# A change to a kernel

A Trainium2 kernel in raw Bass. Each change is traced through the code before it is run; then its result is given, and at the end why.

## The inputs

From the reference program:

~~~python
D_MODEL = 1024
BATCH = 1
SEQ = 2048
DEPTH = 1
DEC_BATCH = 8
DEC_SEQ = 4
PAST_LEN = 2048
PAGE_SIZE = 128
HEAD_DIM = 64
ATT_WIDTH = D_MODEL // 2
ATT_HEADS = ATT_WIDTH // HEAD_DIM
SSM_WIDTH = D_MODEL - ATT_WIDTH
SSM_CH = 16
SSM_GROUPS = SSM_WIDTH // SSM_CH
SSM_STATE = 64
DILATIONS = ((128, 1), (512, 4), (2048, 16))
MAX_SPAN = max(w for w, _ in DILATIONS)
Q_BLOCK = 128
FFN_HIDDEN = -(-8 * D_MODEL // (3 * 256)) * 256
N_MOD = 6
EPS = 1e-6
kernel_name = 'hymba_s5_longnet_decode_step'
~~~

The reference program's inputs, by name, type and shape:

~~~text
x_prompt: float32 [1, 2048, 1024]
x_sample: float32 [8, 4, 1024]
cache_k: float32 [1, 8, 2048, 8, 64]
cache_v: float32 [1, 8, 2048, 8, 64]
state_ssm_re: float32 [1, 8, 32, 64]
state_ssm_im: float32 [1, 8, 32, 64]
c_prompt: float32 [1, 1024]
c_sample: float32 [8, 1024]
norm1_g: float32 [1, 1024]
norm2_g: float32 [1, 1024]
w_ada: float32 [1, 1024, 6144]
b_ada: float32 [1, 6144]
w_in: float32 [1, 1024, 2048]
q_gain: float32 [1, 64]
k_gain: float32 [1, 64]
ssm_a_re: float32 [1, 32, 64]
ssm_a_im: float32 [1, 32, 64]
ssm_log_dt: float32 [1, 32]
ssm_b_re: float32 [1, 32, 64, 16]
ssm_b_im: float32 [1, 32, 64, 16]
ssm_c_re: float32 [1, 32, 16, 64]
ssm_c_im: float32 [1, 32, 16, 64]
ssm_d: float32 [1, 512]
w_glu: float32 [1, 512, 512]
attn_out_g: float32 [1, 512]
ssm_out_g: float32 [1, 512]
w_out: float32 [1, 1024, 1024]
w_gate: float32 [1, 1024, 2816]
w_up: float32 [1, 1024, 2816]
w_down: float32 [1, 2816, 1024]
~~~

## The kernel

This version passes the check below. Parts that the changes do not touch are left out, as marked.

~~~python
import concourse.bass as bass
from concourse import mybir
from contextlib import ExitStack
import math
F32 = mybir.dt.float32
F32R = mybir.dt.float32r
ALU = mybir.AluOpType
ACT = mybir.ActivationFunctionType
AX = mybir.AxisListType
D = 1024
SEQ = 2048
NB, TS = 8, 4
NS = NB * TS
ROWS = SEQ + NS
HEADS, HD = 8, 64
AW = HEADS * HD
SW = D - AW
GROUPS, CH, ST = 32, 16, 64
PAST = 2048
FF = 2816
NMOD = 6
EPS = 1e-6
KT = D // 128
class Steps:
    def __init__(self, eng, sem, base=0):
        self.eng, self.sem, self.base, self.n = eng, sem, base, 0
# ... lines 27 to 29 left out
    def wait(self):
        self.eng.wait_ge(self.sem, self.base + self.n)
# ... lines 32 to 34 left out
class Pool_:
    def __init__(self, nc, ctx, suffix=""):
        self.nc, self.ctx, self.suffix, self.nums = nc, ctx, suffix, []
        ctx.callback(self.clear)
    def sb(self, name, shape, dt=F32):
        return self.ctx.enter_context(self.nc.sbuf_tensor(name + self.suffix, shape, dt))
    def ps(self, name, shape):
        return self.ctx.enter_context(self.nc.psum_tensor(name + self.suffix, shape, F32))
    def sem(self, name):
        handle = self.ctx.enter_context(self.nc.semaphore(name + self.suffix))
        self.nums.append(handle.num)
        return handle
# ... lines 47 to 59 left out
    def sem2(self, name):
        return [self.sem(f"{name}{p}") for p in range(2)]
class Turn:
    def __init__(self, add, i=None, mult=0):
        self.add, self.i, self.mult = add, i, mult
    def __add__(self, k):
        return Turn(self.add + k, self.i, self.mult)
    def times(self, num, den=1):
        c = self.add // den * num
        return c if self.i is None else self.i * (self.mult // den * num) + c
    @property
    def idx(self):
        return self.times(1)
    def slot(self, n):
        return self.add % n
def run_steps(eng, step, sections, mult):
    for first, end, looped in sections:
        if looped:
            with eng.Fori(0, (end - first) // mult) as i:
                for j in range(mult):
                    step(Turn(first + j, i, mult))
        else:
            for n in range(first, end):
                step(Turn(n))
def lookahead(eng, ahead, behind, tiles, sections):
    ahead(Turn(0))
    def step(n):
        if n.i is not None or n.add + 1 < tiles:
            ahead(n + 1)
        behind(n)
    run_steps(eng, step, sections, 2)
def wait(eng, sem, value):
    if not isinstance(value, int) or value > 0:
        eng.wait_ge(sem, value)
# ... lines 94 to 107 left out
        P = Pool_(nc, ctx)
# ... lines 109 to 168 left out
def load_modulation(sp, t, dst, which, sem, sample):
    if not sample:
        sp.dma_start(dst, t["mod"][0:1, which * D:(which + 1) * D].broadcast_to([128, D])).then_inc(sem, 16)
    else:
        m = t["mod"]
        src = bass.AP(m.tensor, (NMOD * D) + which * D, [[NMOD * D, NB], [0, TS], [1, D]])
        sp.dma_start(dst, src).then_inc(sem, 16)
def projection_stage(nc, t, const, w_in_sb, s_win):
    TILES = SEQ // 128 + 1
    SECTIONS = ((0, TILES - 3, True), (TILES - 3, TILES, False))
    with ExitStack() as ctx:
        P = Pool_(nc, ctx)
# ... lines 181 to 198 left out
        S = {n: P.sem2("p_" + n) for n in names}
# ... lines 200 to 312 left out
                dve.tensor_copy(hT[:, p, 4:8, 0:r], hT_ps[:, 512:1024].rearrange("p (k n) -> p k n", n=128)[:, :, 0:r]).then_inc(S["hTd"][p], 1)
# ... lines 314 to 317 left out
            def step(n):
                r, p, i = rows_of(n), n.slot(2), n.times(1, 2)
                pool.wait_ge(S["qkn"][p], i + 1)
                v = qk[0:r, p].rearrange("p (j a d) -> p j a d", j=2, d=HD)
                g = gqk[0:r, :].rearrange("p (j d) -> p j d", j=2).unsqueeze(2).broadcast_to([r, 2, HEADS, HD])
                pool.tensor_tensor(v, v, g, ALU.mult).then_inc(S["qkg"][p], 1)
            run_steps(pool, step, SECTIONS, 2)
DILATIONS = ((2048, 16), (512, 4), (128, 1))
QB = 128
# ... lines 327 to 329 left out
def attention_stage(nc, t, const):
    BLOCKS = SEQ // QB
    STEPS = BLOCKS * len(DILATIONS)
# ... lines 333 to 354 left out
        P = Pool_(nc, ctx)
# ... lines 356 to 384 left out
            def store(n):
                pool.wait_ge(o_sb, n.times(1) + 1)
                pool.dma_start(rows(t["o"][n.add // BLOCKS], n), o[:, n.slot(2)].unsqueeze(1)).then_inc(o_stored[n.slot(2)], 16)
# ... lines 388 to 392 left out
            def step(n):
                p, r = n.slot(2), n.slot(4)
                wait(sp, kT_ps, n.times(1) - 1)
                sp.dma_start(q[:, p].unsqueeze(1), rows(t["q"], n)).then_inc(qk_loaded[p], 16)
                sp.dma_start(k[:, p].unsqueeze(1), rows(t["k_prompt"], n)).then_inc(qk_loaded[p], 16)
                wait(sp, pv_done, n.times(4) - 8)
                sp.dma_start(v[:, r].unsqueeze(1), rows(t["v_prompt"], n)).then_inc(v_loaded[r], 16)
# ... lines 400 to 419 left out
            def step(n):
                first, last = n.i is None and n.add == 0, n.i is None and n.add == STEPS - 1
                if not first:
                    probs_out(n + -1, 1)
                if not last:
                    keys_out(n + 1)
                if not first:
                    probs_out(n + -1, 3)
                exps(n, 0)
                exps(n, 1)
# ... lines 430 to 479 left out
            def step(n):
                first, last = n.i is None and n.add == 0, n.i is None and n.add == STEPS - 1
                for quad in range(2):
                    if not last:
                        (queries, keys)[quad](n + 1)
                    if not first:
                        probs(n + -1, 2 * quad)
                        probs(n + -1, 2 * quad + 1)
                    scores(n, quad)
                    if not first:
                        values(n + -1, 2 * quad)
                        values(n + -1, 2 * quad + 1)
# ... lines 492 to 530 left out
            def step(n):
                first, last = n.i is None and n.add == 0, n.i is None and n.add == STEPS - 1
                if not last:
                    queries_out(n + 1)
                for quad in range(2):
                    if not first:
                        probs_out(n + -1, 2 * quad)
                    maxima(n, quad)
                if not first:
                    outputs_out(n + -1)
# ... lines 541 to 545 left out
LC = 8
GB = 8
BLKS = GROUPS // GB
NCH = SEQ // LC
HALF = NCH // 128
# ... lines 551 to 555 left out
def bc(ap, shape):
    return ap.broadcast_to(shape)
def state_space_constants_stage(nc, t, const, keep):
    with ExitStack() as ctx:
        P = Pool_(nc, ctx)
# ... lines 561 to 710 left out
        def _(dve):
# ... lines 712 to 782 left out
            base = st.n
            with dve.Fori(0, BLKS) as i:
# ... lines 785 to 815 left out
                for g in range(GB):
                    last = dve.scalar_tensor_tensor(m_sb[:, g, :], const["ident"][:, :], dblk[:, g:g + 1], psM[:, g * 128:(g + 1) * 128],
# ... lines 818 to 822 left out
def state_space_stage(nc, t, const, keep):
    with ExitStack() as ctx:
        P = Pool_(nc, ctx)
# ... lines 826 to 835 left out
        G = P.sb("y_G", [128, 2, NCH])
# ... lines 837 to 857 left out
        up = t["u"][0:SEQ, :].rearrange("(h k s) c -> k h s c", h=HALF, s=LC)
# ... lines 859 to 863 left out
        def _(sp):
            def constants_in(n):
                sp.dma_start(zc[:, n.slot(2)].unsqueeze(1), t["zc"].rearrange("b p x -> p b x")[:, bass.ds(n.idx, 1), :]).then_inc(d_zc[n.slot(2)], 16)
            def step(n):
                cols = bass.ds(n.times(128), 128)
                wait(sp, yp, n.times(GB) - GB)
                constants_in(n)
                wait(sp, grouped, n.times(1))
                for h in range(HALF):
                    sp.dma_start(u[:, h], up[:, h, :, cols]).then_inc(d_u, 16)
                sp.dma_start(uS[:, TS:, :], us[:, :, cols]).then_inc(d_u, 16)
                wait(sp, uTp, n.times(1))
                for j, name in enumerate(("state_ssm_re", "state_ssm_im", "state_ssm_im", "state_ssm_re")):
                    for b in range(NB):
                        sp.dma_start(hin[b * GB:(b + 1) * GB, j, :], t[name][b, bass.ds(n.times(GB), GB), :]).then_inc(d_h, 16)
# ... lines 879 to 882 left out
        def _(pool):
            pool.memset(uSg[:, :, 0:TS, :], 0.0)
            pool.memset(H[:, :, :, 0:1], 0.0).then_inc(zeroed, 1)
            def step(n):
                tabs = zc[:, n.slot(2), Z_T:Z_COLS].rearrange("p (a g k) -> p a g k", a=2, g=GB)
                pool.wait_ge(d_zc[n.slot(2)], n.times(16, 2) + 16)
                for g in range(GB):
                    q, at = g % 2, n.times(GB) + g
# ... lines 891 to 894 left out
                    last = pool.tensor_tensor(fin[:, :, g:g + 1], tabs[:, :, g, NCH - 1:NCH],
# ... lines 896 to 902 left out
        def _(act):
            act.wait_ge(zeroed, 1)
            def step(n):
                cols = bass.ds(n.times(128), 128)
# ... lines 907 to 916 left out
                for g in range(GB):
                    act.wait_ge(yp, n.times(GB) + g + 1)
                    ps = ps_y[g % 2]
# ... lines 920 to 926 left out
                rows = bass.ds(n.times(GB), GB)
# ... lines 928 to 938 left out
        def _(pe):
            pe.wait_ge(zeroed, 1)
            def step(n):
# ... lines 942 to 946 left out
                ident = const["ident"]
# ... lines 948 to 961 left out
                def v(g):
                    at = n.times(GB) + g
# ... lines 964 to 967 left out
                def out(g):
                    at = n.times(GB) + g
                    ps = ps_y[g % 2]
# ... lines 971 to 999 left out
        def _(dve):
            def step(n):
# ... lines 1002 to 1024 left out
                for g in range(GB):
                    q, at = g % 2, n.times(GB) + g
# ... lines 1027 to 1041 left out
def sample_attention_stage(nc, t, const):
    TILES = 9
# ... lines 1044 to 1051 left out
    with ExitStack() as ctx:
        P = Pool_(nc, ctx)
# ... lines 1054 to 1069 left out
        ps_t = [P.ps(f"b_ps_t{x}", [128, 512]) for x in range(2)]
# ... lines 1071 to 1082 left out
                for name, new, dst, dstn, sem in (("cache_k", "k_new", kt, kn, d_k), ("cache_v", "v_new", vt, vn, d_v)):
# ... lines 1084 to 1101 left out
        def _(pool):
# ... lines 1103 to 1105 left out
            last = mask[:, 2 * TS * 128:TILES * 128]
            new = mask[:, TILES * 128:].rearrange("p (a k) -> p a k", a=3)
# ... lines 1108 to 1117 left out
        def _(pe):
            ident = const["ident"]
            def transposes(n):
                p = n.slot(2)
                pe.wait_ge(d_k[p], n.times(160, 2) + 160)
                for g in range(GT):
# ... lines 1124 to 1129 left out
                    for j in range(PAIRS):
                        cols = slice(j * 128, (j + 1) * 128)
# ... lines 1132 to 1144 left out
            def values(n):
# ... lines 1146 to 1157 left out
            def step(n):
                last = n.i is None and n.add == NB - 1
                if not last:
                    transposes(n + 1)
                values(n)
                if not last:
                    scores(n + 1)
                pe.wait_ge(omd, n.times(1) + 1)
                pe.matmul(ps_f[:, :], sel[:, :], om[:, :], start=True, stop=True).then_inc(fp, 1)
# ... lines 1167 to 1176 left out
            def step(n):
                act.wait_ge(shift, n.times(1) + 1)
                wait(act, rd, n.times(1))
                act.activation(pr[:, :], pr[:, :], ACT.Exp, scale=SCALE, bias=ntop[:, :], accum_out=den[:, :]).then_inc(exped, 1)
                if n.i is not None or n.add < NB - 1:
                    keys_out(n + 1)
                act.wait_ge(fo, n.times(1) + 1)
                act.dma_start(t["att_new"][bass.ds(n.times(TS), TS), :], out[:, :]).then_inc(d_o, 16)
# ... lines 1185 to 1236 left out
def mix_stage(nc, t, const):
    TILES = SEQ // 128 + 1
    SECTIONS = ((0, 1, False), (1, TILES - 4, True), (TILES - 4, TILES, False))
    KS = SW // 128
    NP = len(DILATIONS)
    with ExitStack() as ctx:
        P = Pool_(nc, ctx)
# ... lines 1244 to 1255 left out
        wd = P.sb("c_wd", [128, NP, HEADS])
# ... lines 1257 to 1259 left out
        ym = P.sb("c_ym", [128, SW])
        ss = P.sb("c_ss", [128, 3, 2])
        junk = P.sb("c_junk", [128, D])
        m = P.sb("c_m", [128, D])
        mT = P.sb("c_mT", [128, KT, 128])
# ... lines 1265 to 1271 stand in the diff
        ps_w = P.ps("c_ps_w", [128, D])
        ps_h = P.ps("c_ps_h", [128, D])
        d_w, d_g = P.sem("c_dw"), P.sem("c_dg")
        d_a, d_x, d_1, d_h = P.sem2("c_da"), P.sem2("c_dx"), P.sem2("c_d1"), const["h2_stored"]
        (ready, yTp, yTs, gap, expd, merged, oasq, glu, sig, ymd, roots, recips, md, mTp, mTa, mTd, wo, x1d, x1sq, r2, h2d, hTp, hTa, hTd,
         s_dve, s_mul, s_rec, s_fold) = (P.sem("c_" + v) for v in ("ready", "yTp", "yTs", "gap", "expd", "merged", "oasq", "glu_s", "sig", "ymd", "roots",
             "recips", "md", "mTp", "mTa", "mTd", "wo", "x1d", "x1sq", "r2", "h2d", "hTp", "hTa", "hTd", "s_dve", "s_mul", "s_rec", "s_fold"))
        block = ctx.enter_context(nc.Block())
        def wait_store(eng, n):
            p = n.slot(2)
            wait(eng, d_h[1 - p], n.times(16, 2) + (16 if p else 0))
        def exists(n):
            return n.i is not None or 0 <= n.add < TILES
        @block.sync
        def _(sp):
            def load_a(n):
                p, r = n.slot(2), rows_of(n)
                if is_sample(n):
                    sp.dma_start(ot[0:r, p, 0, 0:AW], t["att_new"]).then_inc(d_a[p], 16)
# ... lines 1291 to 1293 left out
            def load_x(n):
                p, r = n.slot(2), rows_of(n)
                sp.dma_start(x[0:r, p], t["x_sample"] if is_sample(n) else t["x_prompt"][tile_rows(n), :]).then_inc(d_x[p], 16)
            load_a(Turn(0))
            sp.dma_start(w_glu[:, :, :], t["w_glu"].rearrange("(k p) n -> p k n", p=128)).then_inc(d_w, 16)
            sp.dma_start(w_out[:, :, :], t["w_out"].rearrange("(k p) n -> p k n", p=128)).then_inc(d_g, 16)
            for k in range(KT):
                name, at = ("attn_out_g", k) if k < AW // 128 else ("ssm_out_g", k - AW // 128)
                sp.dma_start(gain[:, k:k + 1], t[name].rearrange("(n o) -> n o", o=1)[at * 128:(at + 1) * 128, :]).then_inc(d_g, 16)
            sp.dma_start(g2[:, :], t["norm2_g"].rearrange("(o n) -> o n", o=1).broadcast_to([128, D])).then_inc(d_g, 16)
# ... lines 1304 to 1312 left out
            def step(n):
                p, r = n.slot(2), rows_of(n)
                if exists(n + 3):
                    sp.wait_ge(ymd, n.times(1) + 2)
                    sp.wait_ge(merged, n.times(1) + 2)
                    load_a(n + 3)
                sp.wait_ge(x1d, n.times(1) + 1)
                if exists(n + 2):
                    load_x(n + 2)
                sp.dma_start(t["x1"][tile_rows(n), :], x1[0:r, p]).then_inc(d_1[p], 16)
            run_steps(sp, step, SECTIONS, 2)
            for p in range(2):
                sp.wait_ge(d_1[p], 16 * ((TILES + 1 - p) // 2))
        @block.gpsimd
        def _(pool):
            def store_h(n):
                r = rows_of(n)
# ... lines 1330 to 1336 stand in the diff
                pool.tensor_tensor(h2[0:r, :], h2[0:r, :], B2[0:r, j], ALU.add).then_inc(h2d, 1)
                if n.i is not None or n.add > 0:
                    store_h(n + -1)
            run_steps(pool, step, SECTIONS, 2)
            store_h(Turn(TILES - 1))
            for p in range(2):
                pool.wait_ge(d_h[p], 16 * ((TILES + 1 - p) // 2))
        @block.tensor
        def _(pe):
            ident = const["ident"]
            def gates(n):
                r, p = rows_of(n), n.slot(2)
                pe.wait_ge(d_a[p], n.times(32, 2) + 32)
                for k in range(KS):
                    mm = pe.transpose(ps_yT[:, k * 128:k * 128 + r], y[0:r, p, k * 128:(k + 1) * 128], ident[0:r, 0:r])
                mm.then_inc(yTp, 1)
                if n.i is None and n.add == 0:
                    pe.wait_ge(d_w, 16)
# ... lines 1355 to 1385 left out
            def step(n):
                last = n.i is None and n.add == TILES - 1
                if not last:
                    gates(n + 1)
                project(n)
                if n.i is not None or n.add > 0:
                    normed_T(n + -1)
                if not last:
                    merged_T(n + 1)
# ... lines 1395 to 1400 left out
        def _(act):
            def ahead(n):
# ... lines 1403 to 1405 left out
                act.activation(yT[:, :, 0:r], ps_yT[:, :].rearrange("p (k n) -> p k n", n=128)[:, :, 0:r], ACT.Copy).then_inc(yTs, 1)
# ... lines 1407 to 1421 left out
                wait(act, mTp, n.times(1))
                act.wait_ge(recips, n.times(1) + 1)
                act.activation(m[0:r, 0:AW], oa[0:r, :], ACT.Copy, scale=ss[0:r, 2, 0:1]).then_inc(md, 1)
                act.activation(m[0:r, AW:], ym[0:r, :], ACT.Copy, scale=ss[0:r, 2, 1:2]).then_inc(md, 1)
            def halves(n):
# ... lines 1427 to 1433 stand in the diff
                act.wait_ge(mTp, n.times(1) + 1)
                act.activation(mT[:, 0:4, 0:r], ps_mT[:, 0:512].rearrange("p (k n) -> p k n", n=128)[:, :, 0:r], ACT.Copy).then_inc(mTa, 1)
            def step(n):
                r, p = rows_of(n), n.slot(2)
                last = n.i is None and n.add == TILES - 1
                if not last:
                    ahead(n + 1)
                if n.i is not None or n.add > 0:
                    halves(n + -1)
                if not last:
                    mT_out(n + 1)
                act.wait_ge(x1d, n.times(1) + 1)
                act.wait_ge(oasq, (n.times(2) + 4) if not last else 2 * TILES)
                act.activation(junk[0:r, :], x1[0:r, p], ACT.Square, accum_out=s2[0:r, 0:1]).then_inc(x1sq, 1)
# ... lines 1448 to 1454 left out
        def _(dve):
            dve.wait_ge(d_g, 16 * (KT + 8))
            for k in range(KT):
                dve.tensor_scalar(w_out[:, k], w_out[:, k], gain[:, k:k + 1], None, ALU.mult)
            for j, r in ((0, 128), (1, NS)):
                last = dve.scalar_tensor_tensor(A2[0:r, j], A2[0:r, j], 1.0, g2[0:r, :], ALU.add, ALU.mult)
# ... lines 1461 to 1464 left out
            def ahead(n):
# ... lines 1466 to 1472 left out
                else:
# ... lines 1474 to 1476 left out
                    dve.tensor_tensor(wt[:, :, :], mx, bc(big[:, :].unsqueeze(1), [128, NP, HEADS]), ALU.subtract).then_inc(gap, 1)
                    dve.wait_ge(expd, n.times(1) + 1)
                    st.link(dve.tensor_tensor(wd[:, :, :], wt[:, :, :], ot[:, p, :, AW + HEADS:], ALU.mult))
                    st.link(dve.tensor_tensor(big[:, :], wd[:, 0], wd[:, 1], ALU.add))
                    st.link(dve.tensor_tensor(big[:, :], big[:, :], wd[:, 2], ALU.add))
                    st.link(dve.reciprocal(big[:, :], big[:, :]))
                    st.link(dve.tensor_tensor(wt[:, :, :], wt[:, :, :], bc(big[:, :].unsqueeze(1), [128, NP, HEADS]), ALU.mult))
                    part = [ot[:, p, a, 0:AW].rearrange("p (h d) -> p h d", h=HEADS) for a in range(NP)]
                    for a in range(NP):
                        st.did(dve.tensor_tensor(part[a], part[a], bc(wt[:, a, :].unsqueeze(2), [128, HEADS, HD]), ALU.mult))
                    st.wait()
                    st.link(dve.tensor_tensor(o3, part[0], part[1], ALU.add))
                    dve.tensor_tensor(o3, o3, part[2], ALU.add).then_inc(merged, 1)
                    assert st.n == FOLD
                dve.wait_ge(sig, n.times(1) + 1)
                dve.tensor_tensor(ym[0:r, :], y[0:r, p], sg[0:r, :], ALU.mult).then_inc(ymd, 1)
                dve.wait_ge(roots, n.times(1) + 1)
# ... lines 1494 to 1502 stand in the diff
                dve.wait_ge(mTp, n.times(1) + 1)
                dve.tensor_copy(mT[:, 4:8, 0:r], ps_mT[:, 512:].rearrange("p (k n) -> p k n", n=128)[:, :, 0:r]).then_inc(mTd, 1)
            def step(n):
                r, p, j = rows_of(n), n.slot(2), 1 if is_sample(n) else 0
                last = n.i is None and n.add == TILES - 1
                if not last:
# ... lines 1509 to 1511 left out
                dve.tensor_tensor(x1[0:r, p], ps_w[0:r, :], gate1[0:r, j], ALU.mult).then_inc(s_mul, 1)
                dve.wait_ge(d_x[p], n.times(16, 2) + 16)
                dve.wait_ge(s_mul, n.times(1) + 1)
                dve.tensor_tensor(x1[0:r, p], x1[0:r, p], x[0:r, p], ALU.add).then_inc(x1d, 1)
                if n.i is not None or n.add > 0:
                    halves(n + -1)
                if not last:
# ... lines 1519 to 1522 left out
                wait(dve, hTp, n.times(1))
                dve.scalar_tensor_tensor(h2[0:r, :], x1[0:r, p], s2[0:r, 2:3], A2[0:r, j], ALU.mult, ALU.mult).then_inc(s_dve, 1)
            ahead(Turn(0))
            mT_out(Turn(0))
# ... lines 1527 to 1727 stand in the diff
    sgn = P.sb("sgn", [128, 1])
    nsgn = P.sb("nsgn", [128, 1])
    turn = P.sb("turn", [128, 128])
    s_ident = P.sem("s_ident")
    block_ctx = nc.Block()
    with block_ctx as block:
        @block.gpsimd
        def _(pool):
            pool.memset(ident[:, :], 0.0).then_inc(s_ident, 1)
            pool.wait_ge(s_ident, 1)
            pool.affine_select(out=ident[:, :], in_=ident[:, :], compare_op=ALU.not_equal, fill=1.0,
                               base=0, pattern=[[-1, 128]], channel_multiplier=1).then_inc(s_ident, 1)
# ... lines 1740 to 1744 left out
            for v, below in ((sgn, -1.0), (nsgn, 1.0)):
                pool.affine_select(out=v[:, :], in_=v[:, :], compare_op=ALU.is_ge, fill=below, base=ST - 1,
                                   pattern=[[0, 1]], channel_multiplier=-1)
            for fill, base in ((-1.0, -ST), (1.0, ST)):
                pool.affine_select(out=turn[:, :], in_=turn[:, :], compare_op=ALU.not_equal, fill=fill,
                                   base=base, pattern=[[-1, 128]], channel_multiplier=1).then_inc(s_ident, 1)
                pool.wait_ge(s_ident, 5 + (base > 0))
    return {"ident": ident, "eps": eps, "sgn": sgn, "nsgn": nsgn, "turn": turn}
# ... lines 1753 to 1759 stand in the diff
        P = Pool_(nc, ctx)
        const = constants(nc, P)
        const.update(o_stored=P.sem2("o_stored"), h2_stored=P.sem2("h2_stored"), windows_moved=P.sem("windows_moved"))
        with ExitStack() as c2:
            P2 = Pool_(nc, c2)
            w_in_sb = P2.sb("w_in_sb", [128, KT, 2 * D])
            s_win = P.sem("s_win")
# ... lines 1767 to 1805 left out
    for i, (name, shape, _) in enumerate(OUTS):
# ... lines 1807 to 1810 left out
~~~

## The check

Each version is built for the chip and then run in the instruction-level simulator with its race detector on. The run must end, and the outputs must be finite and agree with the reference within bounds. A version can fail by a data race, a semaphore race, a deadlock, NaN or inf, wrong values, a read of memory that it has not written, or a refusal by the build. The simulator fills memory that was never written with NaN and refuses most reads of bytes that still belong to an earlier tile.

## Change 1, to the kernel above

~~~diff
--- before.py
+++ after.py
@@ -1265,7 +1265,7 @@
         x1 = P.sb("c_x1", [128, 2, D])
         s2 = P.sb("c_s2", [128, 3])
         h2 = P.sb("c_h2", [128, D])
-        h2T = P.sb("c_h2T", [128, KT, 128])
+        h2T = P.sb("c_h2T", [128, 2, KT, 128], F32R)
         ps_yT = P.ps("c_ps_yT", [128, 512])
         ps_glu = P.ps("c_ps_glu", [128, 512])
         ps_mT = P.ps("c_ps_mT", [128, D])
@@ -1330,7 +1330,7 @@
                 pool.wait_ge(hTa, n.times(1) + 1)
                 pool.wait_ge(hTd, n.times(1) + 1)
                 cols = tile_rows(n)
-                pool.dma_start(t["h2T"][:, :, cols], h2T[:, :, 0:r]).then_inc(d_h[n.slot(2)], 16)
+                pool.dma_start(t["h2T"][:, :, :, cols], h2T[:, :, :, 0:r].bitcast(F32)).then_inc(d_h[n.slot(2)], 16)
             def step(n):
                 r, j = rows_of(n), 1 if is_sample(n) else 0
                 pool.wait_ge(s_dve, n.times(1) + 1)
@@ -1427,7 +1427,7 @@
                 r = rows_of(n)
                 act.wait_ge(hTp, n.times(1) + 1)
                 wait_store(act, n)
-                act.activation(h2T[:, 0:4, 0:r], ps_h[:, 0:512].rearrange("p (k n) -> p k n", n=128)[:, :, 0:r], ACT.Copy).then_inc(hTa, 1)
+                act.activation(h2T[:, 0, :, 0:r], ps_h[:, :].rearrange("p (k n) -> p k n", n=128)[:, :, 0:r], ACT.Copy).then_inc(hTa, 1)
             def mT_out(n):
                 r = rows_of(n)
                 wait(act, wo, n.times(1))
@@ -1494,9 +1494,9 @@
                 dve.reciprocal(ss[0:r, 2, :], ss[0:r, 1, :]).then_inc(recips, 1)
             def halves(n):
                 r = rows_of(n)
-                dve.wait_ge(hTp, n.times(1) + 1)
-                wait_store(dve, n)
-                dve.tensor_copy(h2T[:, 4:8, 0:r], ps_h[:, 512:].rearrange("p (k n) -> p k n", n=128)[:, :, 0:r]).then_inc(hTd, 1)
+                dve.wait_ge(hTa, n.times(1) + 1)
+                dve.tensor_tensor(h2T[:, 1, :, 0:r], ps_h[:, :].rearrange("p (k n) -> p k n", n=128)[:, :, 0:r],
+                                  h2T[:, 0, :, 0:r].bitcast(F32), ALU.subtract).then_inc(hTd, 1)
             def mT_out(n):
                 r = rows_of(n)
                 wait(dve, wo, n.times(1))
@@ -1527,201 +1527,251 @@
             run_steps(dve, step, SECTIONS, 2)
             halves(Turn(TILES - 1))
 FOLD = 11
-def ffn_block(nc, t, const, a, e, cuts, window):
-    HC = FF // 128
-    W = e - a
-    FULL = W // 128
-    TILES = [(j, 128) for j in range(FULL)] + ([(FULL, NS)] if W % 128 else [])
-    TURNED = [TILES[g:g + 4] for g in range(0, len(TILES), 4)]
-    C, G = len(cuts), len(TURNED)
-    DOWN = ((0, 2, False), (2, KT - 2, True), (KT - 2, KT, False))
-    UP = ((0, 2, False), (2, HC - 2, True), (HC - 2, HC, False))
+FB = 4
+FCUTS = (((0, 512),), ((0, 512),), ((0, 512),), ((0, 272), (272, 544)))
+FW = (512, 512, 512, 544)
+HC = FF // 128
+UP_PIECES = 2 * HC
+HALF_PIECES = HC // 2
+PIECES = UP_PIECES + 2 * HALF_PIECES
+RAW, SPLIT = 4, 4
+def ffn_stage(nc, t, const):
+    UBASE = [HC * sum(len(c) for c in FCUTS[:b]) for b in range(FB + 1)]
+    TILES = [[(j * 128, 128) for j in range(4)] + ([(416, NS)] if FW[b] > 512 else []) for b in range(FB)]
+    TBASE = [2 * sum(len(x) for x in TILES[:b]) for b in range(FB + 1)]
+    def units(b):
+        return [(n, c, UBASE[b] + n * len(FCUTS[b]) + c) for n in range(HC) for c in range(len(FCUTS[b]))]
+    def up_bank(b, u, j):
+        return 4 * (b % 2) + 2 * (u % 2) + j
+    def down_bank(b, h, j):
+        near, far = 4 * (b % 2), 4 * (1 - b % 2)
+        if h == 0:
+            return (far + j) if j < 4 else near
+        order = [near, near + 1, near + 2, near + 3] if len(TILES[b]) == 4 else [near + 1, near + 2, near + 3, far, far + 1]
+        return order[j]
+    def tile_at(b, h, j):
+        return TBASE[b] + h * len(TILES[b]) + j
+    def bank_free(b, h, j):
+        bank = down_bank(b, h, j)
+        if h == 1:
+            for i in range(len(TILES[b])):
+                if down_bank(b, 0, i) == bank:
+                    return None, tile_at(b, 0, i) + 1
+            return UBASE[b + 1], None
+        if j == 4:
+            return UBASE[b + 1], None
+        if b == 0:
+            return None, None
+        return None, TBASE[b]
+    def piece_freed(eng, p):
+        b, i = divmod(p, PIECES)
+        if i < UP_PIECES:
+            eng.wait_ge((gated, upped)[i % 2], UBASE[b] + (i // 2 + 1) * len(FCUTS[b]))
+        else:
+            h, q = divmod(i - UP_PIECES, HALF_PIECES)
+            if q < HALF_PIECES - 1:
+                eng.wait_ge(w_used, (2 * b + h) * (HALF_PIECES - 1) + q + 1)
+            else:
+                eng.wait_ge(down, TBASE[b] + (h + 1) * len(TILES[b]))
     with ExitStack() as ctx:
-        P = Pool_(nc, ctx, f"_{a}")
-        h2T = P.sb("f_h2T", [128, KT, W])
-        aT = P.sb("f_aT", [128, HC, W])
-        w = P.sb("f_w", [128, 2, 2, KT, 128])
-        h2s = P.sb("f_h2s", [128, 2, KT, W], F32R)
-        ws = P.sb("f_ws", [128, 2, 2, 2, KT, 128], F32R)
-        wd = P.sb("f_wd", [128, 2, HC, 128])
+        P = Pool_(nc, ctx, "_f")
+        h2 = P.sb("f_h2", [128, 2, KT, 544], F32R)
+        aT = P.sb("f_aT", [128, 2, HC, 544], F32R)
+        raw = P.sb("f_raw", [128, RAW, 1024])
+        ws = P.sb("f_ws", [128, SPLIT, 2, 1024], F32R)
         gate2 = P.sb("f_gate2", [128, 2, D])
         sl = P.sb("f_sl", [128, 2, 512])
-        dT = P.sb("f_dT", [128, W])
-        xb = P.sb("f_x1", [128, 2, len(TILES), 128])
-        yb = P.sb("f_y", [128, 2, len(TILES), 128])
-        ps = [[P.ps(f"f_ps{p}{x}", [128, 512]) for x in range(C)] for p in range(2)]
-        ps_t = [P.ps(f"f_ps_t{x}", [128, 512]) for x in range(2)]
-        d_h, d_g = P.sem("f_dh"), P.sem("f_dg")
-        d_w, d_wd, d_x, d_y = P.sem2("f_dw"), P.sem2("f_dwd"), P.sem2("f_dx"), P.sem2("f_dy")
-        gated, upped, silued, hidden, down, down_out, turned, scaled, y_done = (
-            P.sem("f_" + v) for v in ("gated", "upped", "silued", "hidden", "down", "down_out", "turned", "scaled", "y_done"))
-        h_hi, h_lo, w_hi, w_lo = (P.sem("f_" + v) for v in ("h_hi", "h_lo", "w_hi", "w_lo"))
+        tmp = P.sb("f_tmp", [128, 2, 512])
+        yb = P.sb("f_y", [128, 5, 512])
+        ps = [P.ps(f"f_ps{x}", [128, 512]) for x in range(8)]
+        d_h = [P.sem(f"f_dh{k}") for k in range(KT)]
+        d_raw = [P.sem(f"f_draw{x}") for x in range(RAW)]
+        d_g, d_x, d_y = P.sem("f_dg"), P.sem("f_dx"), P.sem("f_dy")
+        (w_hi, w_lo, w_used, gated, upped, silued, product, a_hi, a_lo, down, turned, added) = (P.sem("f_" + v) for v in (
+            "w_hi", "w_lo", "w_used", "gated", "upped", "silued", "product", "a_hi", "a_lo", "down", "scaled", "added"))
         d_m = const["windows_moved"]
         block = ctx.enter_context(nc.Block())
-        XN = 16 * (2 if len(TILES) > FULL else 1)
-        def piece(arr, p, arr_t, cols):
-            yield arr[:, p, 0:FULL], arr_t[0].rearrange("(j p) n -> p j n", p=128)[:, :, cols]
-            if len(TILES) > FULL:
-                yield arr[0:NS, p, FULL], arr_t[1][:, cols]
+        w_in = {n: t[n].rearrange("(k p) n -> p k n", p=128) for n in ("w_gate", "w_up")}
         @block.sync
         def _(sp):
-            sp.dma_start(h2T[:, :, :], t["h2T"][:, :, a:e]).then_inc(d_h, 16)
-            def load_w(n):
-                p = n.slot(2)
-                wait(sp, w_lo, n.times(1) - 1)
-                cols = bass.ds(n.times(128), 128)
-                for j, name in enumerate(("w_gate", "w_up")):
-                    sp.dma_start(w[:, p, j], t[name].rearrange("(k p) n -> p k n", p=128)[:, :, cols]).then_inc(d_w[p], 16)
-            def load_d(n):
-                p = n.slot(2)
-                cols = bass.ds(n.times(128), 128)
-                wait(sp, down, n.times(C) - C)
-                sp.dma_start(wd[:, p], t["w_down"].rearrange("(k p) n -> p k n", p=128)[:, :, cols]).then_inc(d_wd[p], 16)
-                wait(sp, y_done, n.times(1) - 1)
-                for dst, src in piece(xb, p, (t["x1"][a:a + FULL * 128, :], t["x1"][a + FULL * 128:e, :]), cols):
-                    sp.dma_start(dst, src).then_inc(d_x[p], 16)
-            load_w(Turn(0))
-            load_w(Turn(1))
-            for j in range(2):
-                load_modulation(sp, t, gate2[0:(128, NS)[j], j], 5, d_g, j == 1)
-            load_d(Turn(0))
-            load_d(Turn(1))
-            run_steps(sp, load_w, ((2, HC, True),), 2)
-            run_steps(sp, load_d, ((2, KT, True),), 2)
+            def load_h(b):
+                if b:
+                    sp.wait_ge(upped, UBASE[b])
+                for k in range(KT):
+                    sp.dma_start(h2[:, :, k, 0:FW[b]].bitcast(F32), t["h2T"][:, :, k, b * 512:b * 512 + FW[b]]).then_inc(d_h[k], 16)
+            load_h(0)
+            for b in range(FB):
+                for i in range(PIECES):
+                    p = b * PIECES + i
+                    if p >= RAW:
+                        sp.wait_ge(w_lo, p - RAW + 1)
+                    if i < UP_PIECES:
+                        n, j = divmod(i, 2)
+                        src = w_in[("w_gate", "w_up")[j]][:, :, n * 128:(n + 1) * 128]
+                        dst = raw[:, p % RAW, :].rearrange("p (k n) -> p k n", k=KT)
+                    else:
+                        h, q = divmod(i - UP_PIECES, HALF_PIECES)
+                        src = t["w_down"].rearrange("(k p) n -> p k n", p=128)[:, 2 * q:2 * q + 2, h * 512:(h + 1) * 512]
+                        dst = raw[:, p % RAW, :].rearrange("p (k n) -> p k n", k=2)
+                    sp.dma_start(dst, src).then_inc(d_raw[p % RAW], 16)
+                    if b == 0 and i == RAW - 1:
+                        for j in range(2):
+                            rows = (slice(0, 128), slice(96, 128))[j]
+                            load_modulation(sp, t, gate2[rows, j], 5, d_g, j == 1)
+                    if i == UP_PIECES + 6 and b < FB - 1:
+                        load_h(b + 1)
         @block.gpsimd
         def _(pool):
-            cache, new, out = (t[x] for x in window[:3])
-            for b in range(*window[3:5]):
-                pool.wait_ge(hidden, (4 * (b - window[3]) + 1) * C)
-                pool.dma_start(out[b, 0:PAST - TS, :], cache[b, TS:PAST, :]).then_inc(d_m, 16)
-                pool.dma_start(out[b, PAST - TS:PAST, :], new[b * TS:(b + 1) * TS, :]).then_inc(d_m, 16)
-            pool.wait_ge(d_m, window[5])
+            moves = [(src, new, out, s) for src, new, out in (("cache_k", "k_new", "k_sample"), ("cache_v", "v_new", "v_sample")) for s in range(NB)]
+            def move(i):
+                src, new, out, s = moves[i]
+                pool.dma_start(t[out][s, 0:PAST - TS, :], t[src][s, TS:PAST, :]).then_inc(d_m, 16)
+                pool.dma_start(t[out][s, PAST - TS:PAST, :], t[new][s * TS:(s + 1) * TS, :]).then_inc(d_m, 16)
+            def load_x(b, h):
+                cols = slice(h * 512, (h + 1) * 512)
+                before = 16 * (b * 2 + h + (1 if b == FB - 1 and h else 0))
+                if before:
+                    pool.wait_ge(d_y, before)
+                at = b * 512
+                pool.dma_start(yb[:, 0:4, :], t["x1"][at:at + 512, cols].rearrange("(j p) n -> p j n", p=128)).then_inc(d_x, 16)
+                if b == FB - 1:
+                    pool.dma_start(yb[96:128, 4, :], t["x1"][SEQ:ROWS, cols]).then_inc(d_x, 16)
+            for b in range(FB):
+                load_x(b, 0)
+                for i in range(4):
+                    pool.wait_ge(product, UBASE[b] + (2 + 5 * i) * len(FCUTS[b]))
+                    move(4 * b + i)
+                for h in range(2):
+                    if h:
+                        load_x(b, 1)
+                    halves = 2 * b + h + 1
+                    pool.wait_ge(d_x, 16 * (halves + max(0, halves - 2 * FB + 2)))
+                    for j, (_, r) in enumerate(TILES[b]):
+                        n = tile_at(b, h, j)
+                        rows = slice(0, 128) if r == 128 else slice(96, 128)
+                        pool.wait_ge(turned, n + 1)
+                        if r < 128:
+                            pool.wait_ge(added, n)
+                        pool.tensor_tensor(yb[rows, j, :], yb[rows, j, :], tmp[rows, n % 2, :], ALU.add).then_inc(added, 1)
+                    cols = slice(h * 512, (h + 1) * 512)
+                    pool.wait_ge(added, tile_at(b, h, len(TILES[b]) - 1) + 1)
+                    pool.dma_start(t["y_prompt"][b * 512:b * 512 + 512, cols].rearrange("(j p) n -> p j n", p=128), yb[:, 0:4, :]).then_inc(d_y, 16)
+                    if b == FB - 1:
+                        pool.dma_start(t["y_sample"][:, cols], yb[96:128, 4, :]).then_inc(d_y, 16)
+            pool.wait_ge(d_m, 16 * 4 * NB)
+            pool.wait_ge(d_y, 16 * (2 * FB + 2))
         @block.tensor
         def _(pe):
-            pe.wait_ge(h_lo, 1)
-            def up(n):
-                p = n.slot(2)
-                pe.wait_ge(w_lo, n.times(1) + 1)
-                for c, (c0, c1) in enumerate(cuts):
-                    wait(pe, hidden, n.times(C) - C + c + 1)
-                    for j, sem in enumerate((gated, upped)):
-                        parts = [(k, a, b) for k in range(KT) for a, b in ((0, 0), (0, 1), (1, 0))]
-                        for k, a, b in parts:
-                            mm = pe.matmul(ps[j][c][:, 0:c1 - c0], ws[:, p, a, j, k, :], h2s[:, b, k, c0:c1],
-                                           start=((k, a, b) == parts[0]), stop=((k, a, b) == parts[-1]))
-                        mm.then_inc(sem, 1)
-            def product(n):
-                p = n.slot(2)
-                pe.wait_ge(d_wd[p], n.times(16, 2) + 16)
-                for c, (c0, c1) in enumerate(cuts):
-                    wait(pe, down_out, n.times(C) - 2 * C + c + 1)
-                    for k in range(HC):
-                        mm = pe.matmul(ps[p][c][:, 0:c1 - c0], wd[:, p, k, :], aT[:, k, c0:c1], start=(k == 0), stop=(k == HC - 1))
-                    mm.then_inc(down, 1)
-            def turn_back(n):
-                pe.wait_ge(down_out, n.times(C) + C)
-                for g, tiles in enumerate(TURNED):
-                    before = g - 1 if g > 1 else max(x for x in range(G) if x % 2 == g) + 1 - G
-                    wait(pe, scaled, n.times(G) + before)
-                    for j, r in tiles:
-                        mm = pe.transpose(ps_t[g % 2][0:r, (j % 4) * 128:(j % 4 + 1) * 128], dT[:, j * 128:j * 128 + r], const["ident"][:, :])
-                    mm.then_inc(turned, 1)
-            run_steps(pe, up, ((0, 2, False), (2, HC, True)), 2)
-            pe.wait_ge(hidden, HC * C)
-            product(Turn(0))
-            def step(n):
-                if n.i is not None or n.add < KT - 1:
-                    product(n + 1)
-                turn_back(n)
-            run_steps(pe, step, DOWN, 2)
+            for b in range(FB):
+                C = len(FCUTS[b])
+                for n, c, u in units(b):
+                    c0, c1 = FCUTS[b][c]
+                    if u - UBASE[b] >= 2:
+                        pe.wait_ge(product, u - 1)
+                    elif b:
+                        pe.wait_ge(turned, tile_at(b - 1, 0, 3) + 1)
+                    for j in range(2):
+                        p = b * PIECES + 2 * n + j
+                        if c == 0:
+                            pe.wait_ge(w_lo, p + 1)
+                        out = ps[up_bank(b, u, j)][:, 0:c1 - c0]
+                        for k in range(KT):
+                            if u == UBASE[b] and j == 0:
+                                pe.wait_ge(d_h[k], 16 * (b + 1))
+                            for x, (a, y) in enumerate(((0, 0), (0, 1), (1, 0))):
+                                mm = pe.matmul(out, ws[:, p % SPLIT, a, k * 128:(k + 1) * 128], h2[:, y, k, c0:c1],
+                                               start=(k == 0 and x == 0), stop=(k == KT - 1 and x == 2))
+                        mm.then_inc((gated, upped)[j], 1)
+                for h in range(2):
+                    for q in range(HALF_PIECES):
+                        p = b * PIECES + UP_PIECES + h * HALF_PIECES + q
+                        pe.wait_ge(w_lo, p + 1)
+                        for k in (2 * q, 2 * q + 1):
+                            if h == 0:
+                                pe.wait_ge(a_lo, UBASE[b] + (k + 1) * C)
+                            for j, (at, r) in enumerate(TILES[b]):
+                                if k == 0:
+                                    unit, tile = bank_free(b, h, j)
+                                    if unit is not None:
+                                        pe.wait_ge(product, unit)
+                                    if tile is not None:
+                                        pe.wait_ge(turned, tile)
+                                for x, (a, y) in enumerate(((0, 0), (0, 1), (1, 0))):
+                                    mm = pe.matmul(ps[down_bank(b, h, j)][:, :], aT[:, a, k, at:at + 128],
+                                                   ws[:, p % SPLIT, y, (k % 2) * 512:(k % 2 + 1) * 512],
+                                                   start=(k == 0 and x == 0), stop=(k == HC - 1 and x == 2))
+                                if k == HC - 1:
+                                    mm.then_inc(down, 1)
+                        if q < HALF_PIECES - 1:
+                            mm.then_inc(w_used, 1)
         @block.scalar
         def _(act):
-            def silu(n):
-                for c, (c0, c1) in enumerate(cuts):
-                    q = (n.add * C + c) % 2
-                    act.wait_ge(gated, n.times(C) + c + 1)
-                    wait(act, hidden, n.times(C) + c - 1)
-                    act.activation(sl[:, q, 0:c1 - c0], ps[0][c][:, 0:c1 - c0], ACT.Silu).then_inc(silued, 1)
-            def out(n):
-                for c, (c0, c1) in enumerate(cuts):
-                    act.wait_ge(down, n.times(C) + c + 1)
-                    wait(act, turned, n.times(G))
-                    act.activation(dT[:, c0:c1], ps[n.slot(2)][c][:, 0:c1 - c0], ACT.Copy).then_inc(down_out, 1)
-            def store(n):
-                p = n.slot(2)
-                act.wait_ge(y_done, n.times(1) + 1)
-                for src, dst in piece(yb, p, (t["y_prompt"][a:a + FULL * 128, :], t["y_sample"]), bass.ds(n.times(128), 128)):
-                    act.dma_start(dst, src).then_inc(d_y[p], 16)
-            def rounded(n):
-                p = n.slot(2)
-                act.wait_ge(d_w[p], n.times(32, 2) + 32)
-                wait(act, upped, n.times(C) - C)
-                act.activation(ws[:, p, 0], w[:, p], ACT.Copy).then_inc(w_hi, 1)
-            def up_step(n):
-                if n.i is not None or n.add < HC - 1:
-                    rounded(n + 1)
-                silu(n)
-            act.wait_ge(d_h, 16)
-            act.activation(h2s[:, 0], h2T[:, :, :], ACT.Copy).then_inc(h_hi, 1)
-            rounded(Turn(0))
-            run_steps(act, up_step, UP, 2)
-            out(Turn(0))
-            def step(n):
-                if n.i is not None or n.add < KT - 1:
-                    out(n + 1)
-                store(n)
-            run_steps(act, step, DOWN, 2)
-            for p in range(2):
-                act.wait_ge(d_y[p], XN * KT // 2)
+            def rounded(p):
+                act.wait_ge(d_raw[p % RAW], 16 * (p // RAW + 1))
+                if p >= SPLIT:
+                    piece_freed(act, p - SPLIT)
+                act.activation(ws[:, p % SPLIT, 0], raw[:, p % RAW], ACT.Copy).then_inc(w_hi, 1)
+            for b in range(FB):
+                base = b * PIECES
+                if b == 0:
+                    for p in range(SPLIT):
+                        rounded(p)
+                for n, c, u in units(b):
+                    c0, c1 = FCUTS[b][c]
+                    act.wait_ge(gated, u + 1)
+                    if u >= 2:
+                        act.wait_ge(product, u - 1)
+                    act.activation(sl[:, u % 2, 0:c1 - c0], ps[up_bank(b, u, 0)][:, 0:c1 - c0], ACT.Silu).then_inc(silued, 1)
+                    if n == 0 and c == 0 and b:
+                        act.wait_ge(down, TBASE[b])
+                    act.wait_ge(product, u + 1)
+                    act.activation(aT[:, 0, n, c0:c1], tmp[:, u % 2, 0:c1 - c0], ACT.Copy).then_inc(a_hi, 1)
+                    if c == len(FCUTS[b]) - 1:
+                        for j in range(2):
+                            rounded(base + 2 * n + j + SPLIT)
+                for i in range(UP_PIECES, PIECES):
+                    if base + i + SPLIT < FB * PIECES:
+                        rounded(base + i + SPLIT)
         @block.vector
         def _(dve):
-            def hide(n):
-                for c, (c0, c1) in enumerate(cuts):
-                    q = (n.add * C + c) % 2
-                    dve.wait_ge(silued, n.times(C) + c + 1)
-                    dve.wait_ge(upped, n.times(C) + c + 1)
-                    dve.tensor_tensor(aT[:, hidden_row(n), c0:c1].rearrange("p o n -> p (o n)"), sl[:, q, 0:c1 - c0], ps[1][c][:, 0:c1 - c0], ALU.mult).then_inc(hidden, 1)
-            def hidden_row(n):
-                return bass.ds(n.idx, 1)
-            def residual(n):
-                p = n.slot(2)
-                cols = bass.ds(n.times(128), 128)
-                wait(dve, d_y[p], n.times(XN, 2))
-                for g, tiles in enumerate(TURNED):
-                    dve.wait_ge(turned, n.times(G) + g + 1)
-                    j0, m = tiles[0][0], sum(r == 128 for _, r in tiles)
-                    if m:
-                        last = dve.tensor_tensor(yb[:, p, j0:j0 + m, :], ps_t[g % 2][:, 0:m * 128].rearrange("p (j n) -> p j n", n=128),
-                                                 bc(gate2[:, 0, cols].unsqueeze(1), [128, m, 128]), ALU.mult)
-                    if m < len(tiles):
-                        last = dve.tensor_tensor(yb[0:NS, p, j0 + m, :], ps_t[g % 2][0:NS, m * 128:(m + 1) * 128], gate2[0:NS, 1, cols], ALU.mult)
-                    last.then_inc(scaled, 1)
-                dve.wait_ge(d_x[p], n.times(XN, 2) + XN)
-                dve.wait_ge(scaled, n.times(G) + G)
-                if len(TILES) > FULL:
-                    dve.tensor_tensor(yb[0:NS, p, FULL], yb[0:NS, p, FULL], xb[0:NS, p, FULL], ALU.add)
-                dve.tensor_tensor(yb[:, p, 0:FULL], yb[:, p, 0:FULL], xb[:, p, 0:FULL], ALU.add).then_inc(y_done, 1)
-            def rest(n):
-                p = n.slot(2)
-                dve.wait_ge(w_hi, n.times(1) + 1)
-                dve.tensor_tensor(ws[:, p, 1], w[:, p], ws[:, p, 0].bitcast(F32), ALU.subtract).then_inc(w_lo, 1)
-            def up_step(n):
-                if n.i is not None or n.add < HC - 1:
-                    rest(n + 1)
-                hide(n)
-            dve.wait_ge(h_hi, 1)
-            dve.tensor_tensor(h2s[:, 1], h2T[:, :, :], h2s[:, 0].bitcast(F32), ALU.subtract).then_inc(h_lo, 1)
-            rest(Turn(0))
-            run_steps(dve, up_step, UP, 2)
-            dve.wait_ge(d_g, 32)
-            run_steps(dve, residual, ((0, KT, True),), 2)
-def ffn_stage(nc, t, const):
-    keys, values = ("cache_k", "k_new", "k_sample"), ("cache_v", "v_new", "v_sample")
-    half = NB // 2
-    ffn_block(nc, t, const, 0, 512, ((0, 512),), keys + (0, half, 16 * NB))
-    ffn_block(nc, t, const, 512, 1024, ((0, 512),), keys + (half, NB, 32 * NB))
-    ffn_block(nc, t, const, 1024, 1536, ((0, 512),), values + (0, half, 48 * NB))
-    ffn_block(nc, t, const, 1536, ROWS, ((0, 272), (272, 544)), values + (half, NB, 64 * NB))
+            def rest(p):
+                dve.wait_ge(w_hi, p + 1)
+                dve.tensor_tensor(ws[:, p % SPLIT, 1], raw[:, p % RAW], ws[:, p % SPLIT, 0].bitcast(F32), ALU.subtract).then_inc(w_lo, 1)
+            def scaled(b, h, j):
+                _, r = TILES[b][j]
+                n = tile_at(b, h, j)
+                rows, g = (slice(0, 128), 0) if r == 128 else (slice(96, 128), 1)
+                cols = slice(h * 512, (h + 1) * 512)
+                dve.wait_ge(down, n + 1)
+                if n >= 2:
+                    dve.wait_ge(added, n - 1)
+                dve.tensor_tensor(tmp[rows, n % 2, :], ps[down_bank(b, h, j)][rows, :], gate2[rows, g, cols], ALU.mult).then_inc(turned, 1)
+            for b in range(FB):
+                base = b * PIECES
+                if b == 0:
+                    for p in range(SPLIT):
+                        rest(p)
+                for n, c, u in units(b):
+                    c0, c1 = FCUTS[b][c]
+                    if b and u - UBASE[b] < 2:
+                        dve.wait_ge(added, TBASE[b] - 1 + u - UBASE[b])
+                    dve.wait_ge(silued, u + 1)
+                    dve.wait_ge(upped, u + 1)
+                    dve.tensor_tensor(tmp[:, u % 2, 0:c1 - c0], sl[:, u % 2, 0:c1 - c0], ps[up_bank(b, u, 1)][:, 0:c1 - c0], ALU.mult).then_inc(product, 1)
+                    dve.wait_ge(a_hi, u + 1)
+                    dve.tensor_tensor(aT[:, 1, n, c0:c1], tmp[:, u % 2, 0:c1 - c0], aT[:, 0, n, c0:c1].bitcast(F32), ALU.subtract).then_inc(a_lo, 1)
+                    if c == len(FCUTS[b]) - 1:
+                        for j in range(2):
+                            rest(base + 2 * n + j + SPLIT)
+                if b == 0:
+                    dve.wait_ge(d_g, 32)
+                for h in range(2):
+                    for q in range(HALF_PIECES):
+                        p = base + UP_PIECES + h * HALF_PIECES + q + SPLIT
+                        if p < FB * PIECES:
+                            rest(p)
+                    for j in range(len(TILES[b])):
+                        scaled(b, h, j)
 def constants(nc, P):
     ident = P.sb("ident", [128, 128])
     eps = P.sb("eps", [128, 1])
@@ -1753,7 +1803,7 @@
 def build(nc, t, stages=("proj", "ssm", "att", "satt", "mix", "ffn")):
     for name, shape in (("mod", [1 + NB, NMOD * D]), ("q", [ROWS, AW]), ("k_new", [NS, AW]), ("v_new", [NS, AW]),
                         ("u", [ROWS, SW]), ("y", [ROWS, SW]), ("zc", [BLKS, 128, Z_COLS]), ("o", [len(DILATIONS), SEQ, OROW]),
-                        ("att_new", [NS, AW]), ("x1", [ROWS, D]), ("h2T", [128, KT, ROWS])):
+                        ("att_new", [NS, AW]), ("x1", [ROWS, D]), ("h2T", [128, 2, KT, ROWS])):
         if name not in t:
             t[name] = nc.dram_tensor("scratch_" + name, shape, F32, kind="Internal").ap()
     with ExitStack() as ctx:
~~~

### Trace

1. Hunks in order.
- Mix tiles: `h2T` becomes `[128, 2, KT, 128]` F32R, growing from 4096 to 8192 bytes.
- `store_h`: DMA of both planes through `.bitcast(F32)` to a four-axis `t["h2T"]`.
- ACT `halves`: writes all eight k of plane 0 from both banks of `ps_h`.
- DVE `halves`: waits on `hTa`, loses `wait_store`, subtracts into plane 1.
- FFN: four `ffn_block` calls become one `ffn_stage` with `h2`, `aT`, `raw`, `ws`, `gate2`, `sl`, `tmp`, `yb`, eight PSUM banks and new semaphores.
- `build`: the DRAM scratch gains the plane axis.

2. Mix: does DVE still respect the old store? `wait_store(act, n)` precedes the ACT write that increments `hTa`. DVE waits `hTa >= n+1`, so store n-1 has landed. The subtract reads plane 0 after that wait, with only one PSUM operand. `store_h` waits on both `hTa` and `hTd`. That closes it.

3. Mix: could PE overwrite bank 0 of `ps_h` while DVE, which now reads it, is still busy? The waits inside `normed_T` are left out. By the printed lines, the h2 of tile n+1 comes from DVE's `s_dve` instruction in step n+1, issued after `halves(n + -1)` of that step, which handles tile n. Pool then waits `s_dve` and increments `h2d`. The Trainium skill states strict FIFO for VectorE, so h2 for n+1 exists only after the bank read of tile n.

4. FFN space, in bytes: h2 34816, aT 95744, raw 16384, ws 32768, gate2 8192, sl 4096, tmp 4096, yb 10240; total 206336. Constants: two 512-byte tables and three 4-byte columns, 1036. Sum 207372; with the state-space `keep` tables, still held from the outer pool (2688), 210060 against about 208 KiB, leaving about 2,700. PSUM: eight tiles of 2 KiB are exactly eight banks.

5. Weight pieces. SP loads p into `raw[p % 4]` after `w_lo >= p-3`, so piece p-4 was read by DVE, and by ACT before it (`w_hi`). ACT rounds p after `d_raw >= 16*(p//4+1)` and `piece_freed(p-4)`.
- p=4 frees piece 0: `gated >= 1`.
- p=48 frees piece 44: `w_used >= 1`.
- p=58 frees piece 54, the last of half 0: `down >= 4`.
- p=66 frees piece 62: h=1, q=7, `w_used >= 18`.

`w_used` rises by 10 per half, matching `(2*b+h)*10+q+1`. Block 3 with C=2 uses `UBASE + (n+1)*2`, after both cuts.

6. Up units. UBASE is 0, 22, 44, 66, 110. Unit 0 uses banks 0 and 1, unit 1 banks 2 and 3; unit 2 waits `product >= 1`, which follows both the silu and the multiply of unit 0. `sl` reuse waits the same count. DVE writes `tmp[u%2]` having already waited `a_hi >= u` for the previous unit, so ACT's read of unit u-2 is over; DVE's own earlier read is over too, since ACT's copy of unit u-1 waited for the product of unit u-1, which DVE issued after that read. `aT` plane 0 in block b waits `down >= TBASE[b]`, all earlier readers.

7. Down banks. TBASE is 0, 8, 16, 24, 34.
- Block 0: half 0 in 4..7, half 1 in 0..3 after `product >= 22`.
- Block 1: ups in 4..7, first two units after `turned >= 4`; half 0 in 0..3 after `turned >= 8`; half 1 in 4..7 after `product >= 44`.
- Block 3: half 0 in 0,1,2,3 (after `turned >= 24`) and 4 (after `product >= 110`); half 1 in 5,6,7 (product), then 0 and 1 after `turned >= 25` and `>= 26`.

Each bank is evacuated before reuse, and no two engines meet in one.

8. `tmp` between product and scale. Scaled tile n waits `added >= n-1`, so tile n-2 was consumed; the first tiles wait `down`, which follows `a_lo`. Back to products in block 1: `added >= 7`, then `>= 8`, which clears tiles 6 and 7 from slots 0 and 1. Closed.

9. Sample tile. Block 3 holds 544 columns; the fifth tile takes 416..543, whose rows 96..127 are columns 512..543, the 32 sample rows. `gate2[96:128, 1]`, `tmp`, PSUM and `yb[96:128, 4]` share that quadrant. The DMA fills exactly those rows, and `d_g >= 32` precedes the first scale.

10. Residual counts. Stores before block 3: six, so `before` is 96. Half 1 of block 3: 16*(7+1)=128, eight stores. `d_x` is 128 at halves=7 and 160 at 8, matching eight and ten loads. Final `d_y` 160. `d_m`: 16 moves of two DMAs, 32*16=512=`16*4*NB`. Each pool store waits for `added` of its last tile.

11. Is there a cycle? DVE in half 0 does rests up to p=58, which need only half 0's `down`, then scales. PE in half 1 has pieces up to 58 and needs 59 after those scales; the scales need Pool, whose moves wait products up to 17*C of 22*C, already past. SP stops at i=50 for `upped >= UBASE[b+1]`, which needs only pieces up to 43. Block b's first unit needs `added >= TBASE[b]-1` from Pool's previous half. No cycle.

12. `h2` loads: each k has its own semaphore; block b waits `16*(b+1)`, and the reload waits for all ups. The DMA writes an F32R tile through an F32 view, so no cast is asked of a HWDGE queue; the Trainium skill ties casts to GpSimd. The bits were rounded when ACT and DVE wrote the F32R planes in mix. The Trainium skill does not say whether a builder demands a rounding producer directly before such a matmul; this stays the residual doubt.

13. Values: products hi·hi, hi·lo and lo·hi are taken for both projections, with `start` on the first and `stop` on the last of each bank. Columns and w_down rows 2q, 2q+1 match `(k % 2)*512`.

14. Weighing: no race, cycle or miscount was found. The riskiest new access is the reuse of `tmp` and the eight banks across blocks, closed by `dve.wait_ge(added, TBASE[b] - 1 + u - UBASE[b])`, `pe.wait_ge(turned, tile_at(b - 1, 0, 3) + 1)` and `bank_free`. The forecast is a pass, with the F32 view into the F32R operand as the main doubt.

Verdict before the run: it passes the check (chance of passing: 77 in 100).

### Result

The version passed the check. It also gave the right result on a Trainium2 chip.

## Why change 1 passed

A near version failed with a data race:

~~~text
RaceCondition: Serialization hazard (Pool instruction with Q7 core 6 reading SBUF partitions 96-111 then Pool instruction with Q7 core 0 reading SBUF partitions 96-111): the earlier instruction is Pool instruction #654 and engine Pool is only synchronized with Pool instructions through #653 when the current instruction issues; two Q7 cores both reading, or both writing, the same 16 SBUF partitions at the same time can corrupt data and hang the Pool engine (seen on trn2 hardware). Make the Pool engine wait for the earlier instruction's completion before it issues the current one.
Earlier instruction:
[cut]
~~~

From that version to this one:

~~~diff
--- before.py
+++ after.py
@@ -1651,4 +1651,6 @@
                         rows = slice(0, 128) if r == 128 else slice(96, 128)
                         pool.wait_ge(turned, n + 1)
+                        if r < 128:
+                            pool.wait_ge(added, n)
                         pool.tensor_tensor(yb[rows, j, :], yb[rows, j, :], tmp[rows, n % 2, :], ALU.add).then_inc(added, 1)
                     cols = slice(h * 512, (h + 1) * 512)
~~~

The fragile place is the change from full-height tiles to the sample tile in block 3. `rows` is `slice(0, 128)` for tiles 0 to 3 and `slice(96, 128)` for tile 4. Settled here: Q7 cores count from the operand's start partition. So partitions 96-111 are read by core 6 in an add starting at 0, and by core 0 in the add starting at 96.

Nothing else separates the two adds. `pool.wait_ge(turned, n + 1)` with n = 28 only implies `added >= 27` (DVE's `dve.wait_ge(added, n - 1)`), so tile 26 is done but tile 27 may still run. `if r < 128: pool.wait_ge(added, n)` demands 28 in half 0 and 33 in half 1, which completes tiles 27 and 32 first. In the other direction, `pool.wait_ge(added, tile_at(b, h, len(TILES[b]) - 1) + 1)` holds the queue at 29, before half 1's adds, and at 34.

The near version lacks only the two added lines. Its message names core 6, then core 0, on partitions 96-111, with Pool synchronized through #653 but not #654. The pair is likely tile 27 and tile 28; the message is cut before naming tiles. The message states the deciding rule, and the Trainium skill also says consecutive Pool instructions are no barrier between cores.

The trace in hindsight. The forecast was right, but no step tested the hazard that the near version hit. Step 9 noted that the sample tile's buffers "share that quadrant", and step 10 mentioned only the store's wait; neither quoted `if r < 128: pool.wait_ge(added, n)` or asked which cores serve the rows. Step 14 named the reuse of `tmp` and the banks as the riskiest access; the near run shows a closer one.

Recounted: 206336 bytes, TBASE and UBASE, `w_used >= 18`, 96, 128, 160 and 512 all agree with the code. Step 3 rested partly on left-out waits in `normed_T`. The pass settles the build doubt of step 12 about the F32 view of the F32R tile; the correct chip run supports the values.

To carry over. When consecutive Pool compute instructions cover the same partitions from different start partitions, check in each direction that a Pool wait on the earlier one's completion stands between them; a wait on another engine's count may cover only the tile before.
